# A change to a kernel

A Trainium2 kernel in Tile for eight cores. Each change is traced through the code before it is run; then its result is given, and at the end why.

## The inputs

From the reference program:

~~~python
D_MODEL = 1024
BATCH = 1
SEQ = 2048
DEPTH = 1
CHUNK = 64
Q_BLOCK = 2 * CHUNK
CONV_WIDTH = 31
D_CONV = D_MODEL // 2
SB_HEADS = 8
SB_HEAD_DIM = 64
D_SB = SB_HEADS * SB_HEAD_DIM
EPS = 1e-6
IN_SIZES = (2 * D_CONV, D_CONV, D_SB, D_SB, D_SB, D_SB, D_MODEL, D_MODEL)
D_IN = sum(IN_SIZES)
IN_SPLITS = tuple(int(i) for i in np.cumsum(IN_SIZES)[:-1])
kernel_name = "hybrid_conformer_conv_stickbreaking_gated"
_drawn_inputs = setup_float32
def setup_float32(seed: int = 0) -> dict:
    key = jax.random.key(0)
    ks = jax.random.split(key, 16)
    f32 = jnp.float32
    x = jax.random.normal(ks[0], (BATCH, SEQ, D_MODEL), f32)
    c = jax.random.normal(ks[1], (BATCH, D_MODEL), f32)
    w_ada = jax.random.normal(ks[2], (DEPTH, D_MODEL, 3 * D_MODEL), f32) * (0.1 * D_MODEL ** -0.5)
    b_small = 0.02 * jax.random.normal(ks[3], (DEPTH, 3 * D_MODEL), f32)
    b_ada = b_small + jnp.concatenate(
        [jnp.zeros((DEPTH, 2 * D_MODEL), f32), jnp.ones((DEPTH, D_MODEL), f32)], axis=-1)
    norm_g = 1.0 + 0.02 * jax.random.normal(ks[4], (DEPTH, D_MODEL), f32)
    w_in = jax.random.normal(ks[5], (DEPTH, D_MODEL, D_IN), f32) * D_MODEL ** -0.5
    q_gain = 1.0 + 0.02 * jax.random.normal(ks[6], (DEPTH, SB_HEAD_DIM), f32)
    k_gain = 1.0 + 0.02 * jax.random.normal(ks[7], (DEPTH, SB_HEAD_DIM), f32)
    w_dw = jax.random.normal(ks[8], (DEPTH, CONV_WIDTH, D_CONV), f32) * CONV_WIDTH ** -0.5
    b_dw = 0.02 * jax.random.normal(ks[9], (DEPTH, D_CONV), f32)
    ln_g = 1.0 + 0.02 * jax.random.normal(ks[10], (DEPTH, D_CONV), f32)
    ln_b = 0.02 * jax.random.normal(ks[11], (DEPTH, D_CONV), f32)
    w_conv_out = jax.random.normal(ks[12], (DEPTH, D_CONV, D_MODEL), f32) * D_CONV ** -0.5
    w_sb_out = jax.random.normal(ks[13], (DEPTH, D_SB, D_MODEL), f32) * D_SB ** -0.5
    w_out = jax.random.normal(ks[14], (DEPTH, D_MODEL, D_MODEL), f32) * D_MODEL ** -0.5
    return {"x": x, "c": c, "w_ada": w_ada, "b_ada": b_ada, "norm_g": norm_g, "w_in": w_in,
            "q_gain": q_gain, "k_gain": k_gain, "w_dw": w_dw, "b_dw": b_dw, "ln_g": ln_g,
            "ln_b": ln_b, "w_conv_out": w_conv_out, "w_sb_out": w_sb_out, "w_out": w_out}
def setup_float32(seed=0):
    import zlib
    import numpy as np
    out = dict(_drawn_inputs(seed))
    spreads = {}
    factors = {'norm_g': 6.537, 'q_gain': 8.0, 'k_gain': 8.0, 'b_dw': 7.866, 'ln_g': 8.0, 'ln_b': 8.0}
    for name, (base, spread) in spreads.items():
        noise = np.random.default_rng([zlib.crc32(name.encode()), seed]).standard_normal(out[name].shape)
        drawn = base * np.exp(spread * noise) if base else spread * noise
        out[name] = __import__('jax').numpy.asarray(drawn.astype(out[name].dtype))
    for name, factor in factors.items():
        out[name] = (out[name] * factor).astype(out[name].dtype)
    return out
def setup_inputs():
    return {k: jnp.asarray(v).astype(jnp.bfloat16) for k, v in setup_float32(0).items()}
~~~

## The kernel

This version passes the check below. Lines that stand in the diff are not repeated here, as marked.

~~~python
# ... lines 1 to 5 stand in the diff
BF = mybir.dt.bfloat16
# ... lines 7 to 12 stand in the diff
def input_shard_spec():
    cores = ("core_a", "core_b", "hbm")
    return {
        "w_ada": (None, None, cores),
        "b_ada": (None, cores),
    }
def _consts():
    eye = np.eye(128, dtype=np.float32)
# ... lines 21 to 106 stand in the diff
        DVE.tensor_mul(cact[:], csg[:], cc[:])
# ... lines 108 to 114 stand in the diff
            (sem,) = col.sems
            inc = col.remote_dma_broadcast_einops(
                mod24[:],
                modr[:].rearrange("o (j e) -> o j e", e=128),
                remote_sem=sem,
# ... lines 120 to 214 stand in the diff
                    PE.matmul(
                        vps[:, i, :],
                        lhsT=wqkv[:, k, 1024 + 128 * m : 1152 + 128 * m],
                        rhs=hrev(k),
# ... lines 219 to 256 stand in the diff
            for k in range(8):
                PE.matmul(
                    b_ps[:], lhsT=wglu[:, k, 512 + 128 * t : 640 + 128 * t], rhs=hT[:, k, :], start=k == 0, stop=k == 7
# ... lines 260 to 289 stand in the diff
                proj256(m_ps[:, i, :], wm, 256 * hp + 128 * i)
            ACT.activation(sm[:, 2 * hp : 2 * hp + 2, :], m_ps[:], ACTF.Sigmoid)
        uc = pl.tile([128, 4, 256], F32, name="uc")
        ucb = pl.tile([128, 4, 256], BF, name="ucb")
        def conv(t):
            c_ps = mm.tile([128, 2, 128], F32, name="c_ps", tag="mm")
            uv = u[:, t, :].rearrange("p (a c) -> p a c", a=2)
# ... lines 297 to 304 stand in the diff
            for t in range(4):
                PE.matmul(mean[:], lhsT=on512, rhs=ucb[:, t, :], start=t == 0, stop=t == 3)
            xsq = pl.tile([128, 4, 256], BF, name="xsq")
            for t in range(4):
                DVE.tensor_sub(uc[:, t, :], uc[:, t, :], mean[:])
                ACT.activation(xsq[:, t, :], uc[:, t, :], ACTF.Square)
            var = mm.tile([128, 256], F32, name="var", tag="mm")
# ... lines 312 to 320 stand in the diff
                ACT.activation(
                    sl[:], uc[:, t, :], ACTF.Sigmoid, scale=cols[:, 12 + t : 13 + t], bias=cols[:, 16 + t : 17 + t]
                )
                DVE.tensor_scalar(
                    uc[:, t, :], uc[:, t, :], cols[:, 12 + t : 13 + t], cols[:, 16 + t : 17 + t], op0=ALU.mult, op1=ALU.add
# ... lines 326 to 349 stand in the diff
                    j = 16 + 4 * q + i
                    PE.matmul(
                        g_ps[:, 128 * i : 128 * i + 128],
                        lhsT=ef[0:24, j : j + 1].broadcast_to([24, 128]),
                        rhs=mod24[:],
# ... lines 355 to 373 stand in the diff
            POOL.memset(s[:, 0:1], 1.0)
            for c in range(0, nb, 4):
                n = min(4, nb - c)
# ... lines 377 to 389 stand in the diff
            POOL.tensor_sub(w[:, 0:n0], s[:, 0:n0], s[:, 1 : 1 + n0])
            o_ps = op_.tile([128, 64], F32, name="o_ps", tag="o")
            for c in range(0, nb, 8):
                n = min(8, nb - c)
                tp = tpp.tile([128, 1024], BF, name="wt_ps", tag="tp")
                for i in range(n):
# ... lines 396 to 404 stand in the diff
                        o_ps[:],
                        lhsT=wt[:, 128 * i : 128 * i + 128],
                        rhs=vsb[:, T - b, :],
                        start=b == 0,
                        stop=b == nb - 1,
                    )
            ob = pl.tile([128, 64], BF, name="ob", tag="ob", bufs=2)
            DVE.tensor_copy(ob[:], o_ps[:])
            ot = op_.tile([64, 128], BF, name="ot", tag="o")
            PE.transpose(ot[:], ob[:], rev)
            DVE.tensor_copy(osend[T // 8][:, T % 8, :], ot[:])
        late = {}
        def open_late():
            t = pw.tile([128, 16384], BF, name="late", tag="slotm")
            late["fall"] = t[:, 0:8192].rearrange("p (r d) -> p r d", r=8)
            late["fin"] = [t[:, 8192:9216], t[:, 9216:10240]]
            late["orecv"] = [t[0:64, 10240 + 1024 * i : 11264 + 1024 * i].rearrange("p (r d) -> p r d", r=8) for i in range(2)]
# ... lines 422 to 435 stand in the diff
            for b in range(2):
                DVE.tensor_mul(og[64 * b : 64 * b + 64], orv[:, :, b, :], gv[:, :, b, ts_])
            yT = late["yT"][a]
            fin = late["fin"][a]
            fall = late["fall"]
            for q in range(2):
                y_ps = mm.tile([128, 4, 128], F32, name="yb_ps", tag="mm")
                for i in range(4):
                    c0 = 512 * q + 128 * i
                    for k in range(4):
                        PE.matmul(
                            y_ps[:, i, :], lhsT=wsb[:, k, c0 : c0 + 128], rhs=og[:, k, :], start=k == 0, stop=k == 3
                        )
                tmp = pl.tile([128, 4, 128], F32, name="ytmp", tag="ytmp", bufs=2)
                DVE.tensor_mul(tmp[:], y_ps[:], sm[:, 8 + 4 * q : 12 + 4 * q, ts_])
                DVE.tensor_add(yT[:, 4 * q : 4 * q + 4, :], tmp[:], yam[:, 4 * q : 4 * q + 4, ts_])
            for q in range(2):
                f_ps = mm.tile([128, 512], F32, name="f_ps", tag="mm")
                qs = slice(512 * q, 512 * q + 512)
                PE.matmul(f_ps[:], lhsT=eye, rhs=xt[:, a, qs], start=True, stop=False)
                for k in range(8):
                    PE.matmul(f_ps[:], lhsT=yT[:, k, :], rhs=wo[:, k, qs], start=False, stop=k == 7)
                if q == 0:
                    ACT.copy(fin[:, qs], f_ps[:])
                else:
# ... lines 461 to 511 stand in the diff
~~~

## The check

Each version is built for the chip and then run in the instruction-level simulator with its race detector on. The run must end, and the outputs must be finite and agree with the reference within bounds. A version can fail by a data race, a semaphore race, a deadlock, NaN or inf, wrong values, a read of memory that it has not written, or a refusal by the build. The simulator fills memory that was never written with NaN and refuses most reads of bytes that still belong to an earlier tile. Tile gives a tile its slot at its first write; tiles of one tag take their slots in the order in which the code first writes them, while other ready work may be reordered; a deadlock over slots is found when the kernel is built.

## Change 1, to the kernel above

~~~diff
--- before.py
+++ after.py
@@ -1,5 +1,6 @@
 import numpy as np
 import ml_dtypes
+from contextlib import ExitStack
 import concourse.bass as bass
 import concourse.tile as tile
 from concourse import mybir
@@ -7,6 +8,7 @@
 F32 = mybir.dt.float32
 ACTF = mybir.ActivationFunctionType
 ALU = mybir.AluOpType
+AX = mybir.AxisListType
 EPS = 1e-6
 NC = 8
 GROUPS = [list(range(NC))]
@@ -21,86 +23,67 @@
     rev = eye[::-1].copy()
     a = np.arange(128)
     mask = np.where(a[None, :] > a[:, None], 0.0, -30000.0).astype(np.float32)
-    bd = np.zeros((128, 128), np.float32)
-    bd[:64, :64] = 1.0 / 64
-    bd[64:, 64:] = 1.0 / 64
     ones = np.full((128, 128), 1.0 / 512, np.float32)
-    return np.concatenate([eye, rev, mask, bd, ones], axis=1).astype(ml_dtypes.bfloat16)
+    return np.concatenate([eye, rev, mask, ones], axis=1).astype(ml_dtypes.bfloat16)
 def kernel(tc, ins, outs):
     nc = tc.nc
     PE, ACT, DVE, POOL, SP = nc.tensor, nc.scalar, nc.vector, nc.gpsimd, nc.sync
     out = outs[0]
-    x = ins["x"][0].rearrange("(n h) d -> n h d", h=32)
+    x32 = ins["x"][0].rearrange("(n h) d -> n h d", h=32)
+    x128 = ins["x"][0].rearrange("(n h) d -> n h d", h=128)
     w_in = ins["w_in"][0].rearrange("(k p) n -> p k n", p=128)
     consts = nc.inline_tensor(_consts(), name="kconsts")
-    eyef = nc.inline_tensor(np.eye(128, dtype=np.float32), name="keyef")
+    eyef = nc.inline_tensor(np.eye(24, dtype=np.float32), name="keyef")
     flags = np.ones((NC, 128, 1), np.float32)
     flags[0] = 0.0
     flagt = nc.inline_tensor(flags, name="kflags")
-    pid = SP.partition_id()
-    from contextlib import ExitStack
-    es = ExitStack()
-    with es:
+    with ExitStack() as es:
         pw = es.enter_context(tc.sbuf_pool(name="pw", bufs=1))
         mm = es.enter_context(tc.psum_pool(name="mm", bufs=2))
-        xt = pw.tile([128, 2, 1024], BF, name="xt")
-        xh = pw.tile([64, 1024], BF, name="xh")
-        x128 = ins["x"][0].rearrange("(n h) d -> n h d", h=128)
-        SP.dma_start(out=xt[:, 0, :], in_=x128[bass.ds(pid, 1), :, :].rearrange("a p d -> (a p) d"))
-        SP.dma_start(out=xt[:, 1, :], in_=x128[bass.ds(pid + 8, 1), :, :].rearrange("a p d -> (a p) d"))
         early = tc.sbuf_pool(name="early", bufs=1)
         pe_ = early.__enter__()
+        cc = pe_.tile([128, 8], BF, name="cc")
+        ACT.dma_start(out=cc[:], in_=ins["c"][0].rearrange("(p k) -> p k", k=8))
         wada = pe_.tile([128, 8, 384], BF, name="wada")
-        SP.dma_start(out=wada[:], in_=ins["w_ada"][0].rearrange("(p k) n -> p k n", k=8))
-        cc = pe_.tile([128, 8], BF, name="cc")
-        POOL.dma_start(out=cc[:], in_=ins["c"][0].rearrange("(p k) -> p k", k=8))
+        wa = ins["w_ada"][0].rearrange("(p k) n -> p k n", k=8)
+        for h in range(2):
+            ACT.dma_start(out=wada[:, 4 * h : 4 * h + 4, :], in_=wa[:, 4 * h : 4 * h + 4, :])
         bada = pe_.tile([1, 384], BF, name="bada")
-        POOL.dma_start(out=bada[:], in_=ins["b_ada"][:, :])
-        SP.dma_start(
-            out=xh[0:32, :], in_=x[bass.ds((pid * 4 + 63) % 64, 1), :, :].rearrange("a p d -> (a p) d")
-        )
-        SP.dma_start(out=xh[32:64, :], in_=x[bass.ds(pid * 4 + 31, 1), :, :].rearrange("a p d -> (a p) d"))
-        kc = pw.tile([128, 640], BF, name="kc")
-        POOL.dma_start(out=kc[:], in_=consts[:, :])
+        ACT.dma_start(out=bada[:], in_=ins["b_ada"][:, :])
+        kc = pw.tile([128, 512], BF, name="kc")
+        ACT.dma_start(out=kc[:], in_=consts[:, :])
         eye = kc[:, 0:128]
         rev = kc[:, 128:256]
         maskb = kc[:, 256:384]
-        bd64 = kc[:, 384:512]
-        on512 = kc[:, 512:640]
-        ef = pw.tile([128, 128], F32, name="ef")
+        on512 = kc[:, 384:512]
+        pid = SP.partition_id()
+        xt = pw.tile([128, 2, 1024], BF, name="xt")
+        xh = pe_.tile([64, 1024], BF, name="xh")
+        SP.dma_start(out=xt[:, 0, :], in_=x128[bass.ds(pid, 1), :, :].rearrange("a p d -> (a p) d"))
+        SP.dma_start(out=xt[:, 1, :], in_=x128[bass.ds(pid + 8, 1), :, :].rearrange("a p d -> (a p) d"))
+        rows = pe_.tile([22, 128], BF, name="rows")
+        ef = pw.tile([24, 24], F32, name="ef")
+        POOL.dma_start(out=rows[0:8, :], in_=ins["norm_g"][0].rearrange("(a b) -> a b", b=128))
         POOL.dma_start(out=ef[:], in_=eyef[:, :])
-        flag = pw.tile([128, 1], F32, name="flag")
-        SP.dma_start(out=flag[:], in_=flagt[bass.ds(pid, 1), :, :].rearrange("a p d -> (a p) d"))
-        rows = pe_.tile([22, 128], BF, name="rows")
-        POOL.dma_start(out=rows[0:8, :], in_=ins["norm_g"][0].rearrange("(a b) -> a b", b=128))
+        POOL.dma_start(out=rows[20:21, 0:64], in_=ins["q_gain"][:, :])
+        POOL.dma_start(out=rows[21:22, 0:64], in_=ins["k_gain"][:, :])
+        POOL.dma_start(out=rows[20:21, 64:128], in_=ins["q_gain"][:, :])
+        POOL.dma_start(out=rows[21:22, 64:128], in_=ins["k_gain"][:, :])
         POOL.dma_start(out=rows[8:12, :], in_=ins["b_dw"][0].rearrange("(a b) -> a b", b=128))
         POOL.dma_start(out=rows[12:16, :], in_=ins["ln_g"][0].rearrange("(a b) -> a b", b=128))
-        POOL.dma_start(out=rows[16:20, :], in_=ins["ln_b"][0].rearrange("(a b) -> a b", b=128))
-        POOL.dma_start(out=rows[20:21, 0:64], in_=ins["q_gain"][:, :])
-        POOL.dma_start(out=rows[20:21, 64:128], in_=ins["q_gain"][:, :])
-        POOL.dma_start(out=rows[21:22, 0:64], in_=ins["k_gain"][:, :])
-        POOL.dma_start(out=rows[21:22, 64:128], in_=ins["k_gain"][:, :])
         wdwr = pe_.tile([31, 512], BF, name="wdwr")
-        POOL.dma_start(out=wdwr[:], in_=ins["w_dw"][0])
-        wqkv = pe_.tile([128, 8, 1536], BF, name="wqkv")
-        for k in range(8):
-            SP.dma_start(out=wqkv[:, k, :], in_=w_in[:, k, 1536:3072])
-        wglu = pw.tile([128, 8, 1024], BF, name="wglu", tag="slotg")
-        for k in range(0, 8, 2):
-            SP.dma_start(out=wglu[:, k : k + 2, :], in_=w_in[:, k : k + 2, 0:1024])
-        wga = pw.tile([128, 8, 512], BF, name="wga")
-        SP.dma_start(out=wga[:], in_=w_in[:, :, 1024:1536])
-        wgb = pw.tile([128, 8, 512], BF, name="wgb")
-        SP.dma_start(out=wgb[:], in_=w_in[:, :, 3072:3584])
-        wm = pw.tile([128, 8, 2048], BF, name="wm", tag="slotm")
-        for k in range(8):
-            SP.dma_start(out=wm[:, k, :], in_=w_in[:, k, 3584:5632])
-        wco = pw.tile([128, 4, 1024], BF, name="wco")
-        SP.dma_start(out=wco[:], in_=ins["w_conv_out"][0].rearrange("(k p) n -> p k n", p=128))
-        wsb = pw.tile([128, 4, 1024], BF, name="wsb")
-        SP.dma_start(out=wsb[:], in_=ins["w_sb_out"][0].rearrange("(k p) n -> p k n", p=128))
+        ACT.dma_start(out=rows[16:20, :], in_=ins["ln_b"][0].rearrange("(a b) -> a b", b=128))
+        ACT.dma_start(out=wdwr[:], in_=ins["w_dw"][0])
+        wqkv = pw.tile([128, 8, 1536], BF, name="wqkv", tag="slotm")
+        modr = pe_.tile([1, 384], F32, name="modr")
+        for k in range(2):
+            SP.dma_start(out=wqkv[:, k, 0:1024], in_=w_in[:, k, 1536:2560])
         p1 = tc.psum_pool(name="p1", bufs=1)
         pp = p1.__enter__()
+        epst = pw.tile([128, 1], F32, name="epst")
+        DVE.memset(epst[:], EPS)
+        zero = pw.tile([128, 1], F32, name="zero")
+        DVE.memset(zero[:], 0.0)
         csg = pe_.tile([128, 8], F32, name="csg")
         ACT.activation(csg[:], cc[:], ACTF.Sigmoid)
         cact = pe_.tile([128, 8], BF, name="cact")
@@ -108,7 +91,6 @@
         mod_ps = mm.tile([1, 384], F32, name="mod_ps", tag="mm")
         for k in range(8):
             PE.matmul(mod_ps[:], lhsT=cact[:, k : k + 1], rhs=wada[:, k, :], start=k == 0, stop=k == 7)
-        modr = pe_.tile([1, 384], F32, name="modr")
         DVE.tensor_add(modr[:], mod_ps[:], bada[:])
         mod24 = pw.tile([24, 128], F32, name="mod24")
         with tc.collective(replica_groups=GROUPS, shared_outs=[mod24[:]], sems=1) as col:
@@ -120,95 +102,127 @@
                 repeat="R o j e -> S (R j o) e",
             )
             col.wait_inc(sem, inc, acquire=[mod24[:]])
+        DVE.tensor_copy(
+            wqkv[0:1, 2:8, 0:1].rearrange("p k o -> p (k o)"), modr[0:1, 0:6]
+        )
+        for k in range(2, 8):
+            SP.dma_start(out=wqkv[:, k, 0:1024], in_=w_in[:, k, 1536:2560])
+        SP.dma_start(
+            out=xh[0:32, :], in_=x32[bass.ds((pid * 4 + 63) % 64, 1), :, :].rearrange("a p d -> (a p) d")
+        )
+        SP.dma_start(out=xh[32:64, :], in_=x32[bass.ds(pid * 4 + 31, 1), :, :].rearrange("a p d -> (a p) d"))
+        flag = pw.tile([128, 1], F32, name="flag")
+        SP.dma_start(out=flag[:], in_=flagt[bass.ds(pid, 1), :, :].rearrange("a p d -> (a p) d"))
+        for k in range(0, 8, 2):
+            SP.dma_start(out=wqkv[:, k : k + 2, 1024:1536], in_=w_in[:, k : k + 2, 2560:3072])
+        wglu = pw.tile([128, 8, 1024], BF, name="wglu", tag="slotg")
+        for k in range(8):
+            SP.dma_start(out=wglu[:, k, :], in_=w_in[:, k, 0:1024])
+        wga = pw.tile([128, 8, 512], BF, name="wga")
+        for k in range(0, 8, 2):
+            SP.dma_start(out=wga[:, k : k + 2, :], in_=w_in[:, k : k + 2, 1024:1536])
+        sq = pe_.tile([128, 1024], F32, name="sq")
+        ss = pe_.tile([128, 3], F32, name="ss")
+        DVE.memset(ss[:], 1024.0)
+        rs0 = pe_.tile([128, 3], F32, name="rs0")
+        rs = pe_.tile([128, 3], F32, name="rs")
+        dhi = pe_.tile([128, 3, 128], BF, name="dhi")
+        dlo = pe_.tile([128, 3, 128], BF, name="dlo")
+        def scale_diag(a):
+            ACT.activation(rs0[:, a : a + 1], ss[:, a : a + 1], ACTF.Sqrt, scale=1.0 / 1024, bias=epst[:])
+            DVE.reciprocal(rs[:, a : a + 1], rs0[:, a : a + 1])
+            DVE.tensor_scalar(dhi[:, a, :], eye, rs[:, a : a + 1], None, op0=ALU.mult)
+            DVE.scalar_tensor_tensor(
+                dlo[:, a, :], eye, rs[:, a : a + 1], dhi[:, a, :], op0=ALU.mult, op1=ALU.subtract
+            )
+        for a in range(2):
+            ACT.activation(sq[:], xt[:, a, :], ACTF.Square, accum_out=ss[:, a : a + 1])
+        for a in range(2):
+            scale_diag(a)
+        hT = pw.tile([128, 8, 320], BF, name="hT")
+        xps = []
+        for q in range(4):
+            xp = pp.tile([128, 2, 256], F32, name="xp", tag="x", bufs=4)
+            xps.append(xp)
+            for i in range(2):
+                j = 2 * q + i
+                for a in range(2):
+                    o_ = xp[:, i, 128 * a : 128 * a + 128]
+                    lw = xt[:, a, 128 * j : 128 * j + 128]
+                    PE.matmul(o_, lhsT=lw, rhs=dhi[:, a, :], start=True, stop=False)
+                    PE.matmul(o_, lhsT=lw, rhs=dlo[:, a, :], start=False, stop=True)
         rps = mm.tile([128, 22], BF, name="rps", tag="mm")
         PE.transpose(rps[:], rows[:], eye[0:22, 0:22])
         cols = pw.tile([128, 22], F32, name="cols")
         DVE.tensor_copy(cols[:], rps[:])
-        dps = mm.tile([128, 4, 32], BF, name="dps", tag="mm")
-        for t in range(4):
-            PE.transpose(dps[:, t, 0:31], wdwr[:, 128 * t : 128 * t + 128], eye[0:31, 0:31])
-        wdwT = pw.tile([128, 4, 31], F32, name="wdwT")
-        DVE.tensor_copy(wdwT[:], dps[:, :, 0:31])
         gain = pw.tile([128, 1], F32, name="gain")
         DVE.tensor_scalar(gain[:], cols[:, 20:21], cols[:, 21:22], 0.125, op0=ALU.mult, op1=ALU.mult)
-        sq = pe_.tile([128, 1024], F32, name="sq")
-        ss = pe_.tile([128, 3], F32, name="ss")
-        DVE.memset(ss[:], 1.0)
-        ACT.activation(sq[:], xt[:, 0, :], ACTF.Square, accum_out=ss[:, 0:1])
-        ACT.activation(sq[:], xt[:, 1, :], ACTF.Square, accum_out=ss[:, 1:2])
-        ACT.activation(sq[0:64, :], xh[:], ACTF.Square, accum_out=ss[0:64, 2:3])
-        ms = pe_.tile([128, 3], F32, name="ms")
-        DVE.tensor_scalar(ms[:], ss[:], 1.0 / 1024, EPS, op0=ALU.mult, op1=ALU.add)
-        rs0 = pe_.tile([128, 3], F32, name="rs0")
-        ACT.activation(rs0[:], ms[:], ACTF.Ln)
-        rs = pe_.tile([128, 3], F32, name="rs")
-        ACT.activation(rs[:], rs0[:], ACTF.Exp, scale=-0.5)
-        xn = pe_.tile([128, 3, 1024], BF, name="xn")
-        DVE.tensor_scalar(xn[0:64, 2, :], xh[:], rs[0:64, 2:3], None, op0=ALU.mult)
-        for a in range(2):
-            DVE.tensor_scalar(xn[:, a, :], xt[:, a, :], rs[:, a : a + 1], None, op0=ALU.mult)
-        hT = pw.tile([128, 8, 320], BF, name="hT")
-        tps = []
-        for q in range(3):
-            tp = pp.tile([128, 3, 320], BF, name=f"tp{q}")
-            tps.append(tp)
-        for j in range(8):
-            tp = tps[j // 3][:, j % 3, :]
-            js = slice(128 * j, 128 * j + 128)
-            for a in range(2):
-                PE.transpose(tp[:, 128 * a : 128 * a + 128], xn[:, a, js], eye)
-            PE.transpose(tp[:, 256:320], xn[0:64, 2, js], eye[0:64, 0:64])
         mps = mm.tile([128, 24], F32, name="mps", tag="mm")
-        PE.transpose(mps[:], mod24[:], ef[0:24, 0:24])
+        PE.transpose(mps[:], mod24[:], ef[:])
         gs = pw.tile([128, 8], F32, name="gs")
         shf = pw.tile([128, 8], F32, name="shf")
+        DVE.scalar_tensor_tensor(gs[:], mps[:, 8:16], 1.0, cols[:, 0:8], op0=ALU.add, op1=ALU.mult)
         DVE.tensor_copy(shf[:], mps[:, 0:8])
-        DVE.scalar_tensor_tensor(gs[:], mps[:, 8:16], 1.0, cols[:, 0:8], op0=ALU.add, op1=ALU.mult)
+        def modulate(eng, o_, i_, j):
+            if eng is DVE:
+                DVE.tensor_scalar(o_, i_, gs[:, j : j + 1], shf[:, j : j + 1], op0=ALU.mult, op1=ALU.add)
+            else:
+                ACT.activation(o_, i_, ACTF.Identity, bias=shf[:, j : j + 1], scale=gs[:, j : j + 1])
         for j in range(8):
-            tp = tps[j // 3][:, j % 3, :]
-            main_o = hT[:, j, :].rearrange("p (a c) -> p a c", a=2)
-            eng = DVE if j % 2 == 0 else ACT
-            for o_, i_ in (
-                (main_o[:, :, 32:160], tp[:, 0:256].rearrange("p (a c) -> p a c", a=2)),
-                (main_o[:, :, 0:32], tp[:, 256:320].rearrange("p (a c) -> p a c", a=2)),
-            ):
-                if eng is DVE:
-                    DVE.tensor_scalar(o_, i_, gs[:, j : j + 1], shf[:, j : j + 1], op0=ALU.mult, op1=ALU.add)
-                else:
-                    ACT.activation(o_, i_, ACTF.Identity, bias=shf[:, j : j + 1], scale=gs[:, j : j + 1])
+            main_o = hT[:, j, :].rearrange("p (a c) -> p a c", a=2)[:, :, 32:160]
+            modulate(
+                (DVE, ACT)[j % 2], main_o, xps[j // 2][:, j % 2, :].rearrange("p (a c) -> p a c", a=2), j
+            )
         def hrev(j):
             return hT[:, j, :].rearrange("p (a c) -> p a c", a=2)[:, :, 159:31:-1]
+        def hone(j, a):
+            return hT[:, j, 160 * a + 32 : 160 * a + 160]
         def hfwd(j):
             return hT[:, j, :].rearrange("p (a c) -> p a c", a=2)[:, :, 32:160]
-        snd = pe_.tile([64, 8, 6, 128], BF, name="snd")
-        epst = pw.tile([128, 1], F32, name="epst")
-        DVE.memset(epst[:], EPS)
-        zero = pw.tile([128, 1], F32, name="zero")
-        DVE.memset(zero[:], 0.0)
-        for hp in range(4):
-            qk = pp.tile([128, 2, 256], F32, name="qk", tag="qk", bufs=2)
+        snd = pe_.tile([64, 8, 4, 128], BF, name="snd")
+        sndv = pe_.tile([64, 8, 2, 128], BF, name="sndv")
+        for a in range(2):
             for i in range(2):
+                qk = pp.tile([128, 512], F32, name="qk", tag="x", bufs=4)
                 for k in range(8):
-                    lw = wqkv[:, k, 512 * i + 128 * hp : 512 * i + 128 * hp + 128]
-                    PE.matmul(qk[:, i, :], lhsT=lw, rhs=hrev(k), start=k == 0, stop=k == 7)
-            sqk = pe_.tile([128, 512], BF, name="sqk", tag="sqk", bufs=2)
-            ACT.activation(sqk[:], qk[:].rearrange("p a b -> p (a b)"), ACTF.Square)
-            sps = pp.tile([128, 512], F32, name="sps", tag="sps", bufs=1)
-            PE.matmul(sps[:], lhsT=bd64, rhs=sqk[:], start=True, stop=True)
-            y0 = pe_.tile([128, 512], F32, name="y0", tag="y0", bufs=2)
-            ACT.activation(y0[:], sps[:], ACTF.Ln, bias=epst[:])
-            y1 = pe_.tile([128, 512], F32, name="y1", tag="y1", bufs=2)
-            ACT.activation(y1[:], y0[:], ACTF.Exp, scale=-0.5)
-            y1v = y1[:].rearrange("p (a b) -> p a b", a=2)
-            sv = snd[:, 2 * hp : 2 * hp + 2, :, :].rearrange("p h c t -> p h (c t)")
-            for e in range(2):
-                es_ = slice(64 * e, 64 * e + 64)
-                DVE.scalar_tensor_tensor(
-                    sv[:, e, 0:256], qk[es_, 0, :], gain[es_, :], y1v[es_, 0, :], op0=ALU.mult, op1=ALU.mult
-                )
-                DVE.tensor_mul(sv[:, e, 256:512], qk[es_, 1, :], y1v[es_, 1, :])
+                    PE.matmul(
+                        qk[:], lhsT=hone(k, a), rhs=wqkv[:, k, 512 * i : 512 * i + 512], start=k == 0, stop=k == 7
+                    )
+                qk3 = qk[:].rearrange("p (h d) -> p h d", d=64)
+                sqk = pe_.tile([128, 512], F32, name="sqk", tag="sqk", bufs=2)
+                ACT.activation(sqk[:], qk[:], ACTF.Square)
+                s8 = pe_.tile([128, 8], F32, name="s8", tag="s8", bufs=2)
+                DVE.tensor_reduce(s8[:], sqk[:].rearrange("p (h d) -> p h d", d=64), axis=AX.X, op=ALU.add)
+                r8 = pe_.tile([128, 8], F32, name="r8", tag="r8", bufs=2)
+                ACT.activation(r8[:], s8[:], ACTF.Sqrt, scale=1.0 / 64, bias=epst[:])
+                i8 = pe_.tile([128, 8], F32, name="i8", tag="i8", bufs=2)
+                DVE.reciprocal(i8[:], r8[:])
+                qn = pe_.tile([128, 8, 64], BF, name="qn", tag="qn", bufs=2)
+                DVE.tensor_mul(qn[:], qk3, i8[:].unsqueeze(2).broadcast_to([128, 8, 64]))
+                tq = pp.tile([128, 4, 128], BF, name="tq", tag="t", bufs=2)
+                for hp in range(4):
+                    PE.transpose(
+                        tq[:, hp, :], qn[:, 2 * hp : 2 * hp + 2, :].rearrange("p h d -> p (h d)"), rev
+                    )
+                sv = snd[:, :, 2 * i + a, :].rearrange("p (m b) t -> p m b t", b=2)
+                if i == 0:
+                    DVE.tensor_scalar(sv[:, :, 0, :], tq[0:64], gain[0:64, :], None, op0=ALU.mult)
+                    ACT.activation(sv[:, :, 1, :], tq[64:128], ACTF.Copy, scale=gain[64:128, :])
+                else:
+                    DVE.tensor_copy(sv[:, :, 0, :], tq[0:64])
+                    ACT.copy(sv[:, :, 1, :], tq[64:128])
+        rcv = pw.tile([64, 8, 4, 128], BF, name="rcv")
+        rcvv = pw.tile([64, 8, 2, 128], BF, name="rcvv")
+        def exchange(dst, src):
+            with tc.collective(replica_groups=GROUPS, shared_outs=[dst], sems=1) as col:
+                (sem,) = col.sems
+                inc = col.remote_dma_broadcast_einops(dst, src, remote_sem=sem, rearrange="R p S f -> S p R f")
+                col.wait_inc(sem, inc, acquire=[dst])
+        exchange(
+            rcv[:].rearrange("p r c t -> p r (c t)"), snd[:].rearrange("p r c t -> p r (c t)")
+        )
         for hp in range(2):
-            vps = pp.tile([128, 2, 256], F32, name="vps", tag="qk", bufs=2)
+            vps = mm.tile([128, 2, 256], F32, name="vps", tag="mm")
             for i in range(2):
                 m = 2 * hp + i
                 for k in range(8):
@@ -219,38 +233,61 @@
                         start=k == 0,
                         stop=k == 7,
                     )
-            sv = snd[:, 4 * hp : 4 * hp + 4, :, :].rearrange("p (m a) c t -> p m a (c t)", a=2)
-            DVE.tensor_copy(sv[:, :, 0, 512:768], vps[0:64])
-            ACT.copy(sv[:, :, 1, 512:768], vps[64:128])
-        rcv = pw.tile([64, 8, 6, 128], BF, name="rcv")
-        with tc.collective(replica_groups=GROUPS, shared_outs=[rcv[:]], sems=1) as col:
-            (sem,) = col.sems
-            inc = col.remote_dma_broadcast_einops(
-                rcv[:].rearrange("p r c t -> p r (c t)"),
-                snd[:].rearrange("p r c t -> p r (c t)"),
-                remote_sem=sem,
-                rearrange="R p S f -> S p R f",
-            )
-            col.wait_inc(sem, inc, acquire=[rcv[:]])
+            sv = sndv[:, 4 * hp : 4 * hp + 4, :, :].rearrange("p (m a) c t -> p m a (c t)", a=2)
+            DVE.tensor_copy(sv[:, :, 0, :], vps[0:64])
+            ACT.copy(sv[:, :, 1, :], vps[64:128])
+        exchange(
+            rcvv[:].rearrange("p r c t -> p r (c t)"), sndv[:].rearrange("p r c t -> p r (c t)")
+        )
+        wgb = pw.tile([128, 8, 512], BF, name="wgb")
+        DVE.tensor_copy(wgb[0:1, 0:8, 0:1].rearrange("p k o -> p (k o)"), sndv[0:1, 0, 0, 0:8])
+        for k in range(0, 8, 2):
+            SP.dma_start(out=wgb[:, k : k + 2, :], in_=w_in[:, k : k + 2, 3072:3584])
+        wm = pw.tile([128, 8, 2048], BF, name="wm", tag="slotm")
+        for k in range(8):
+            SP.dma_start(out=wm[:, k, :], in_=w_in[:, k, 3584:5632])
+        wco = pw.tile([128, 4, 1024], BF, name="wco")
+        SP.dma_start(out=wco[:], in_=ins["w_conv_out"][0].rearrange("(k p) n -> p k n", p=128))
+        wsb = pw.tile([128, 4, 1024], BF, name="wsb")
+        SP.dma_start(out=wsb[:], in_=ins["w_sb_out"][0].rearrange("(k p) n -> p k n", p=128))
+        ACT.activation(sq[0:64, :], xh[:], ACTF.Square, accum_out=ss[0:64, 2:3])
+        scale_diag(2)
+        hps = pp.tile([128, 8, 64], F32, name="hps", tag="x", bufs=4)
+        for j in range(8):
+            lw = xh[:, 128 * j : 128 * j + 128]
+            PE.matmul(hps[:, j, :], lhsT=lw, rhs=dhi[0:64, 2, 0:64], start=True, stop=False)
+            PE.matmul(hps[:, j, :], lhsT=lw, rhs=dlo[0:64, 2, 0:64], start=False, stop=True)
+        for j in range(8):
+            halo_o = hT[:, j, :].rearrange("p (a c) -> p a c", a=2)[:, :, 0:32]
+            modulate((DVE, ACT)[j % 2], halo_o, hps[:, j, :].rearrange("p (a c) -> p a c", a=2), j)
+        dps = pp.tile([128, 4, 32], BF, name="dps", tag="t", bufs=2)
+        for t in range(4):
+            PE.transpose(dps[:, t, 0:31], wdwr[:, 128 * t : 128 * t + 128], eye[0:31, 0:31])
+        wdwT = pw.tile([128, 4, 31], F32, name="wdwT")
+        DVE.tensor_copy(wdwT[:], dps[:, :, 0:31])
+        wdwB = pw.tile([128, 4, 31], BF, name="wdwB")
+        DVE.tensor_copy(wdwB[:], dps[:, :, 0:31])
         p1.__exit__(None, None, None)
         early.__exit__(None, None, None)
         pl = es.enter_context(tc.sbuf_pool(name="pl", bufs=1))
         zp = es.enter_context(tc.psum_pool(name="zp", bufs=3))
         tpp = es.enter_context(tc.psum_pool(name="tpp", bufs=2))
         op_ = es.enter_context(tc.psum_pool(name="op", bufs=1))
-        u = pl.tile([128, 4, 320], BF, name="u")
-        ga = pl.tile([128, 4, 256], BF, name="ga")
-        gb = pl.tile([64, 8, 256], BF, name="gb")
-        sm = pl.tile([128, 16, 256], BF, name="sm")
+        u = pw.tile([128, 4, 320], BF, name="u")
+        ga = pw.tile([128, 4, 256], BF, name="ga")
+        gb = pw.tile([64, 8, 256], BF, name="gb")
+        sm = pw.tile([128, 16, 256], BF, name="sm")
+        yam = pw.tile([128, 8, 256], BF, name="yam")
         vsb = pl.tile([128, 16, 64], BF, name="vsb")
-        yam = pl.tile([128, 8, 256], BF, name="yam")
         diags = {}
-        def build_diag(t):
+        def build_diag(t, eng):
             d = pl.tile([128, 31, 128], BF, name="diag", tag="diag", bufs=2)
             diags[t] = d
-            for j in range(31):
-                e = DVE if t < 2 else POOL
-                e.tensor_scalar(d[:, j, :], eye, wdwT[:, t, j : j + 1], None, op0=ALU.mult)
+            eng.tensor_mul(
+                d[:],
+                eye.unsqueeze(1).broadcast_to([128, 31, 128]),
+                wdwB[:, t, :].unsqueeze(2).broadcast_to([128, 31, 128]),
+            )
         def glu(t):
             a_ps = mm.tile([128, 320], F32, name="a_ps", tag="mm")
             b_ps = mm.tile([128, 320], F32, name="b_ps", tag="mm")
@@ -260,30 +297,28 @@
                 )
             for k in range(8):
                 PE.matmul(a_ps[:], lhsT=wglu[:, k, 128 * t : 128 * t + 128], rhs=hT[:, k, :], start=k == 0, stop=k == 7)
-            sg = pl.tile([128, 320], F32, name="sg", tag="sg", bufs=2)
+            sg = pw.tile([128, 320], F32, name="sg", tag="sg", bufs=1)
             ACT.activation(sg[:], b_ps[:], ACTF.Sigmoid)
             DVE.tensor_mul(u[:, t, :], a_ps[:], sg[:])
             DVE.tensor_scalar(u[:, t, 0:32], u[:, t, 0:32], flag[:], None, op0=ALU.mult)
         def proj256(ps, w, c0):
             for k in range(8):
                 PE.matmul(ps, lhsT=w[:, k, c0 : c0 + 128], rhs=hfwd(k), start=k == 0, stop=k == 7)
-        def gates():
-            for hp in range(2):
-                g_ps = mm.tile([128, 2, 256], F32, name="g_ps", tag="mm")
-                for i in range(2):
-                    proj256(g_ps[:, i, :], wga, 256 * hp + 128 * i)
-                sg = pl.tile([128, 2, 256], F32, name="sgg", tag="sgg", bufs=2)
-                ACT.activation(sg[:], g_ps[:], ACTF.Sigmoid)
-                DVE.tensor_mul(ga[:, 2 * hp : 2 * hp + 2, :], g_ps[:], sg[:])
-            for hp in range(2):
-                g_ps = mm.tile([128, 2, 256], F32, name="g_ps", tag="mm")
-                for i in range(2):
-                    proj256(g_ps[:, i, :], wgb, 256 * hp + 128 * i)
-                sg = pl.tile([128, 2, 256], F32, name="sgg", tag="sgg", bufs=2)
-                ACT.activation(sg[:], g_ps[:], ACTF.Sigmoid)
-                gv = gb[:, 4 * hp : 4 * hp + 4, :].rearrange("p (m a) t -> p m a t", a=2)
-                DVE.tensor_mul(gv[:, :, 0, :], g_ps[0:64], sg[0:64])
-                DVE.tensor_mul(gv[:, :, 1, :], g_ps[64:128], sg[64:128])
+        def gate(w, hp):
+            g_ps = mm.tile([128, 2, 256], F32, name="g_ps", tag="mm")
+            for i in range(2):
+                proj256(g_ps[:, i, :], w, 256 * hp + 128 * i)
+            sg = pw.tile([128, 2, 256], F32, name="sgg", tag="sgg", bufs=1)
+            ACT.activation(sg[:], g_ps[:], ACTF.Sigmoid)
+            return g_ps, sg
+        def gate_a(hp):
+            g_ps, sg = gate(wga, hp)
+            DVE.tensor_mul(ga[:, 2 * hp : 2 * hp + 2, :], g_ps[:], sg[:])
+        def gate_b(hp):
+            g_ps, sg = gate(wgb, hp)
+            gv = gb[:, 4 * hp : 4 * hp + 4, :].rearrange("p (m a) t -> p m a t", a=2)
+            DVE.tensor_mul(gv[:, :, 0, :], g_ps[0:64], sg[0:64])
+            DVE.tensor_mul(gv[:, :, 1, :], g_ps[64:128], sg[64:128])
         def mgate(hp):
             m_ps = mm.tile([128, 2, 256], F32, name="m_ps", tag="mm")
             for i in range(2):
@@ -297,8 +332,19 @@
             for j in range(31):
                 PE.matmul(c_ps[:], lhsT=diags[t][:, j, :], rhs=uv[:, :, j + 2 : j + 130], start=j == 0, stop=j == 30)
             cv = c_ps[:].rearrange("p a c -> p (a c)")
-            DVE.tensor_scalar(uc[:, t, :], cv, cols[:, 8 + t : 9 + t], None, op0=ALU.add)
-            ACT.activation(ucb[:, t, :], cv, ACTF.Identity, bias=cols[:, 8 + t : 9 + t])
+            ACT.activation(uc[:, t, :], cv, ACTF.Identity, bias=cols[:, 8 + t : 9 + t])
+            ACT.activation(ucb[:, t, :], uc[:, t, :], ACTF.Copy)
+        def conv_dve(t, j0, j1):
+            uv = u[:, t, :].rearrange("p (a c) -> p a c", a=2)
+            ucv = uc[:, t, :].rearrange("p (a c) -> p a c", a=2)
+            for j in range(j0, j1):
+                src = uv[:, :, j + 2 : j + 130]
+                if j == 0:
+                    DVE.tensor_scalar(ucv, src, wdwT[:, t, 0:1], cols[:, 8 + t : 9 + t], op0=ALU.mult, op1=ALU.add)
+                else:
+                    DVE.scalar_tensor_tensor(ucv, src, wdwT[:, t, j : j + 1], ucv, op0=ALU.mult, op1=ALU.add)
+            if j1 == 31:
+                ACT.activation(ucb[:, t, :], uc[:, t, :], ACTF.Copy)
         u3 = pl.tile([128, 4, 256], BF, name="u3")
         def lnorm():
             mean = mm.tile([128, 256], F32, name="mean", tag="mm")
@@ -312,9 +358,9 @@
             for t in range(4):
                 PE.matmul(var[:], lhsT=on512, rhs=xsq[:, t, :], start=t == 0, stop=t == 3)
             r0 = pl.tile([128, 256], F32, name="r0")
-            ACT.activation(r0[:], var[:], ACTF.Ln, bias=epst[:])
+            ACT.activation(r0[:], var[:], ACTF.Sqrt, bias=epst[:])
             r1 = pl.tile([128, 256], F32, name="r1")
-            ACT.activation(r1[:], r0[:], ACTF.Exp, scale=-0.5)
+            DVE.reciprocal(r1[:], r0[:])
             for t in range(4):
                 DVE.tensor_mul(uc[:, t, :], uc[:, t, :], r1[:])
                 sl = pl.tile([128, 256], F32, name="sl", tag="sl", bufs=2)
@@ -326,24 +372,24 @@
                 )
                 DVE.tensor_mul(sl[:], sl[:], ga[:, t, :])
                 DVE.tensor_mul(u3[:, t, :], uc[:, t, :], sl[:])
-        def ya():
-            for cp in range(4):
-                y_ps = mm.tile([128, 2, 256], F32, name="y_ps", tag="mm")
-                for i in range(2):
-                    c0 = 256 * cp + 128 * i
-                    for k in range(4):
-                        PE.matmul(
-                            y_ps[:, i, :], lhsT=wco[:, k, c0 : c0 + 128], rhs=u3[:, k, :], start=k == 0, stop=k == 3
-                        )
-                DVE.tensor_mul(yam[:, 2 * cp : 2 * cp + 2, :], y_ps[:], sm[:, 2 * cp : 2 * cp + 2, :])
-        wo = pw.tile([128, 8, 1024], BF, name="wo", tag="slotg")
-        for k in range(0, 8, 2):
-            SP.dma_start(
-                out=wo[:, k : k + 2, :],
-                in_=ins["w_out"][0].rearrange("(k p) n -> p k n", p=128)[:, k : k + 2, :],
-            )
+        def ya(cp):
+            y_ps = mm.tile([128, 2, 256], F32, name="y_ps", tag="mm")
+            for i in range(2):
+                c0 = 256 * cp + 128 * i
+                for k in range(4):
+                    PE.matmul(y_ps[:, i, :], lhsT=wco[:, k, c0 : c0 + 128], rhs=u3[:, k, :], start=k == 0, stop=k == 3)
+            DVE.tensor_mul(yam[:, 2 * cp : 2 * cp + 2, :], y_ps[:], sm[:, 2 * cp : 2 * cp + 2, :])
+        wo_ = {}
+        def load_wo():
+            wo = pw.tile([128, 8, 1024], BF, name="wo", tag="slotg")
+            wo_[0] = wo
+            for k in range(0, 8, 2):
+                SP.dma_start(
+                    out=wo[:, k : k + 2, :],
+                    in_=ins["w_out"][0].rearrange("(k p) n -> p k n", p=128)[:, k : k + 2, :],
+                )
         gbc = pl.tile([128, 1024], F32, name="gbc")
-        def gate_wout():
+        def gate_bc():
             for q in range(2):
                 g_ps = mm.tile([128, 512], F32, name="gb_ps", tag="mm")
                 for i in range(4):
@@ -355,19 +401,21 @@
                         start=True,
                         stop=True,
                     )
-                DVE.tensor_copy(gbc[:, 512 * q : 512 * q + 512], g_ps[:])
-            for k in range(8):
-                POOL.tensor_mul(wo[:, k, :], wo[:, k, :], gbc[:])
+                ACT.copy(gbc[:, 512 * q : 512 * q + 512], g_ps[:])
+        def gate_wout(k0, k1):
+            for k in range(k0, k1):
+                POOL.tensor_mul(wo_[0][:, k, :], wo_[0][:, k, :], gbc[:])
         def kcol(t):
             return rcv[:, t % 8, 2 + t // 8, :]
         def vtrans():
             v_ps = tpp.tile([128, 16, 64], BF, name="v_ps", tag="tp")
             for t in range(16):
-                PE.transpose(v_ps[:, t, :], rcv[:, t % 8, 4 + t // 8, :], eye[0:64, 0:64])
+                PE.transpose(v_ps[:, t, :], rcvv[:, t % 8, t // 8, :], eye[0:64, 0:64])
             DVE.tensor_copy(vsb[:], v_ps[:])
         osend = [pl.tile([64, 8, 128], BF, name=f"os{i}") for i in range(2)]
         def qtile(T):
             nb = T + 1
+            n0 = 128 * nb
             s = pl.tile([128, 2049], F32, name="s", tag="s", bufs=2)
             w = pl.tile([128, 2048], BF, name="w", tag="w", bufs=2)
             qv = rcv[:, T % 8, T // 8, :]
@@ -377,13 +425,10 @@
                 z = zp.tile([128, 512], F32, name="z", tag="z")
                 for i in range(n):
                     b = c + i
-                    PE.matmul(
-                        z[:, 128 * i : 128 * i + 128], lhsT=qv, rhs=kcol(T - b), start=True, stop=b != 0
-                    )
+                    PE.matmul(z[:, 128 * i : 128 * i + 128], lhsT=qv, rhs=kcol(T - b), start=True, stop=b != 0)
                     if b == 0:
                         PE.matmul(z[:, 0:128], lhsT=eye, rhs=maskb, start=False, stop=True)
                 ACT.activation(s[:, 1 + 128 * c : 1 + 128 * (c + n)], z[:, 0 : 128 * n], ACTF.Sigmoid, scale=-1.0)
-            n0 = 128 * nb
             DVE.tensor_tensor_scan(
                 s[:, 1 : 1 + n0], s[:, 1 : 1 + n0], zero[:].broadcast_to([128, n0]), 1.0, op0=ALU.mult, op1=ALU.max
             )
@@ -396,9 +441,9 @@
                     PE.transpose(tp[:, 128 * i : 128 * i + 128], w[:, 128 * (c + i) : 128 * (c + i) + 128], eye)
                 wt = pl.tile([128, 1024], BF, name="wt", tag="wt", bufs=2)
                 if (c // 8) % 2 == 0:
+                    ACT.copy(wt[:, 0 : 128 * n], tp[:, 0 : 128 * n])
+                else:
                     DVE.tensor_copy(wt[:, 0 : 128 * n], tp[:, 0 : 128 * n])
-                else:
-                    ACT.copy(wt[:, 0 : 128 * n], tp[:, 0 : 128 * n])
                 for i in range(n):
                     b = c + i
                     PE.matmul(
@@ -422,14 +467,10 @@
             late["yT"] = [t[:, 12288 + 1024 * i : 13312 + 1024 * i].rearrange("p (r d) -> p r d", r=8) for i in range(2)]
             late["og"] = [t[:, 14336 + 512 * i : 14848 + 512 * i].rearrange("p (r d) -> p r d", r=4) for i in range(2)]
         def send_o(a):
-            with tc.collective(replica_groups=GROUPS, shared_outs=[late["orecv"][a]], sems=1) as col:
-                (sem,) = col.sems
-                inc = col.remote_dma_broadcast_einops(
-                    late["orecv"][a], osend[a][:], remote_sem=sem, rearrange="R p S f -> S p R f"
-                )
-                col.wait_inc(sem, inc, acquire=[late["orecv"][a]])
+            exchange(late["orecv"][a], osend[a][:])
         def final(a):
             ts_ = slice(128 * a, 128 * a + 128)
+            wo = wo_[0]
             og = late["og"][a]
             orv = late["orecv"][a].rearrange("p (m b) t -> p m b t", b=2)
             gv = gb[:].rearrange("p (m b) t -> p m b t", b=2)
@@ -461,51 +502,67 @@
                     DVE.tensor_copy(fin[:, qs], f_ps[:])
             with tc.collective(replica_groups=GROUPS, shared_outs=[fall], sems=1) as col:
                 (sem,) = col.sems
-                inc = col.remote_dma_broadcast_einops(
-                    fall, fin, remote_sem=sem, repeat="R p f -> S p R f"
-                )
+                inc = col.remote_dma_broadcast_einops(fall, fin, remote_sem=sem, repeat="R p f -> S p R f")
                 col.wait_inc(sem, inc, acquire=[fall])
             for r in range(0, 8, 4):
                 SP.dma_start(
                     out=out[0, 1024 * a + 128 * r : 1024 * a + 128 * r + 512, :].rearrange("(r p) d -> p r d", p=128),
                     in_=fall[:, r : r + 4, :],
                 )
-        build_diag(0)
-        build_diag(1)
+        build_diag(0, DVE)
+        build_diag(1, POOL)
         glu(0)
         glu(1)
+        qtile(15)
+        glu(2)
         vtrans()
-        qtile(0)
-        glu(2)
-        qtile(1)
         glu(3)
-        qtile(2)
-        gates()
-        for T in range(3, 8):
-            qtile(T)
-            mgate(T - 3)
+        qtile(14)
+        gate_a(0)
+        gate_a(1)
+        load_wo()
+        conv_dve(3, 0, 8)
+        qtile(13)
         conv(0)
+        conv_dve(3, 8, 16)
+        qtile(12)
+        conv(1)
+        build_diag(2, DVE)
+        conv_dve(3, 16, 24)
+        qtile(11)
+        gate_b(0)
+        gate_b(1)
+        conv_dve(3, 24, 31)
+        conv(2)
+        qtile(10)
+        gate_bc()
+        lnorm()
+        mgate(0)
+        mgate(1)
+        qtile(9)
+        mgate(2)
+        mgate(3)
+        qtile(8)
+        mgate(4)
         mgate(5)
+        qtile(7)
         mgate(6)
         mgate(7)
         open_late()
-        build_diag(2)
+        qtile(6)
+        send_o(1)
+        gate_wout(0, 4)
+        ya(0)
+        ya(1)
+        qtile(5)
+        gate_wout(4, 8)
+        ya(2)
+        ya(3)
+        qtile(4)
+        qtile(3)
+        qtile(2)
+        qtile(1)
+        qtile(0)
         send_o(0)
-        gate_wout()
-        qtile(8)
-        conv(1)
-        build_diag(3)
-        qtile(9)
-        qtile(10)
-        conv(2)
-        qtile(11)
-        conv(3)
-        lnorm()
-        qtile(12)
-        ya()
-        qtile(13)
+        final(1)
         final(0)
-        qtile(14)
-        qtile(15)
-        send_o(1)
-        final(1)
~~~

### Trace

1. The diff, hunk by hunk.
 - Imports: `ExitStack` moves up and `AX` is new.
 - Constants: `bd64` goes, `kc` shrinks to 512 columns, `ef` to [24, 24].
 - Loads: `cc`, `wada`, `bada`, `kc` move to the ACT queue. `wqkv` moves into pool `pw`, tag `slotm`, loaded in pieces. `xh` moves to `pe_`.
 - After the mod24 collective: a DVE copy into `wqkv`, then the remaining loads.
 - Norm: diagonals `dhi`/`dlo` and matmuls into `xps` (tag `x`, bufs 4) replace `xn` and its transposes.
 - Q/K: token-major projection, `tensor_reduce`, transposes into `tq` (tag `t`, bufs 2).
 - Exchange: `rcv` for q/k, `rcvv` for v.
 - Later: `wgb`, `wm`, `wco`, `wsb` load after the exchanges, and the halo is handled afterwards.
 - Main phase: `u`, `ga`, `gb`, `sm`, `yam` move to `pw`; `build_diag` becomes a broadcast product; `conv_dve`, `load_wo` and `gate_bc` are new; the ACT/DVE choice for `wt` swaps.
 - Schedule: `qtile` runs 15 down to 0, `vtrans()` moves, `send_o(1)` precedes `send_o(0)`.

2. Constants. `np.concatenate([eye, rev, mask, ones], axis=1)` gives 4 × 128 = 512 columns, equal to `kc`. `on512 = kc[:, 384:512]` is the fourth block. `ef[:]` at [24, 24] serves `lhsT=ef[0:24, j : j + 1]` with j = 16 + 4q + i, at most 23. In range.

3. `rows`: rows 0:8, 8:12, 12:16, 16:20 and both halves of 20 and 21 are each written before the transpose of all 22 rows. Complete.

4. `wqkv` pieces. k = 0, 1 columns 0:1024 load first. `DVE.tensor_copy(wqkv[0:1, 2:8, 0:1]..., modr[0:1, 0:6])` writes six elements, then k = 2 to 7 load over them; the write-after-write order is Tile's to keep. Columns 1024:1536 load in four pairs. Sources 1536:2560 and 2560:3072 are q, k and v by `IN_SIZES`. All 8 × 1536 elements have a writer before the projections.

5. PSUM in the first phase: `mm` 2 banks, tag `x` 4, tag `t` 2, in all 8. `xp` is 2 × 256 × 4 = 2048 bytes, `hps` 8 × 64 × 4 = 2048, `qk` 2048, each one bank. In `xp`, every pair of matmuls opens with `start=True` and closes before the next opens. Could a later start damage an earlier group? The Trainium skill, on PSUM, says that `first_mm` clears bits and not data, and the earlier groups are finished. Closed. In the second phase 2 + 3 + 2 + 1 = 8 banks, as before.

6. Norm algebra. `lhsT=xt[:, a, 128j:...]` against a diagonal gives x transposed and scaled per token, in the layout [feature, token] that `modulate` expects. `ss` is preset to 1024.0, so rows 64:128 of column 2 have a finite root, and `hps` uses only `dhi[0:64, 2, 0:64]` and `dlo[0:64, 2, 0:64]`. The halo columns 0:32 of `hT` are written before `glu` reads all 320. Sound.

7. Q/K indices. For i = 0, a = 0, `snd[:, :, 0, :]`; for i = 0, a = 1, index 1; for i = 1, a = 1, index 3. `kcol` reads `2 + t // 8` and `qv` reads `T // 8`, matching. `rev` in the transposes reverses tokens as `hrev` did for q and k, and `hrev` still does for v. `tq[0:64]` is [64, 4, 128] and `sv[:, :, 0, :]` is [64, 4, 128]. Matching.

8. Slots. Tag `slotm`: `wqkv`, then `wm`, then `late`. The `wm` loads wait for the v projection, whose weight loads stand earlier on SP, so no cycle arises. `late` is first written by `send_o(1)`, after `mgate(7)`. Tag `slotg`: `wo` is first written in `load_wo()`, after `glu(3)`. Tag `mm` never needs more than two live tiles: `glu` holds `a_ps` and `b_ps`, `lnorm` `mean` then `var`. No cycle seen.

9. Space in the second phase, roughly. `pw`: slots 32768 + 16384, weights `wga`, `wgb`, `wco`, `wsb` 32768, `xt` 4096, `hT` 5120, `rcv` and `rcvv` 12288, `u`, `ga`, `gb`, `sm`, `yam` 20992, `sg` and `sgg` 3328, small tiles about 3000, near 131000. `pl`: diag 15872, `s` 16400, `w` 8192, the rest about 33000, near 73500. About 204500 against the about 208 KiB that the Trainium skill's SBUF page gives as usable. It fits by some 8 KB.

10. The order of the main phase. Printed: `build_diag(0, DVE)`, `build_diag(1, POOL)`, `glu(0)`, `glu(1)`, `qtile(15)`, `glu(2)`, `vtrans()`, `glu(3)`, `qtile(14)`. Who writes `vsb` before its first read? It is created as `vsb = pl.tile([128, 16, 64], BF, name="vsb")`, and the only printed write is `DVE.tensor_copy(vsb[:], v_ps[:])` inside `vtrans()`. `qtile(15)` contains `rhs=vsb[:, T - b, :]` with b from 0 to 15, thus slots 15, 14, down to 0: all of the tile.

11. Can the scheduler place `vtrans` ahead of it? Dependencies follow code order: the matmul read is traced first, the copy second, so the copy becomes a write after a read and must follow it. No earlier write exists for the read to depend on. In the version before, `vtrans()` stood before `qtile(0)`, so every read had its writer. Now all 16 value matmuls of `qtile(15)` read a tile that nothing has written. Its bytes are fresh or hold remains of the `early` pool's tiles. This is certain on every schedule.

12. The remaining places, briefly. `osend[1]` is filled by T = 15 to 8 before `send_o(1)`, `osend[0]` by T = 7 to 0 before `send_o(0)`. `conv_dve(3, ...)` covers taps 0 to 30 in 0:8, 8:16, 16:24, 24:31 and writes `ucb` at the end, before `lnorm()`. `gate_wout` covers k 0 to 7 after `gate_bc()`. `ya(0)` to `ya(3)` run before `final(1)`. These hold.

13. Weighing. The fault met first is the read of `vsb` in `qtile(15)` ahead of `vtrans()`. It does not depend on timing, and the check refuses such a read before any NaN could reach an output. The forecast is a read of memory that was never written.

Verdict before the run: it reads memory that it has not written, or goes out of bounds (chance of passing: 3 in 100).

### Result

The version read memory that it had not written, or went out of bounds.

~~~text
concourse.bass_interp.WorkerFailure: Worker process crashed during simulation: 1 (exit code 1), 2 (exit code 1), 3 (exit code 1), 4 (exit code 1), 5 (exit code 1), 6 (exit code 1), 7 (exit code 1), 8 (exit code 1)
Worker 1 raised RuntimeError: Attempt to read data for sbuf tensor vsb_496 (id: 71) accessed memory that's potentially conflicting with
- wada_105 (line 47, id: 7)
(The other workers' errors are in this exception's `raised`, and on stderr.)
~~~

## Trying a fix

Steps 10 and 11 of the trace found this fault: qtile(15) is written before vtrans(), the only writer of vsb. The message agrees: tensor vsb_496 (id 71) had not yet been written where it was read, so its bytes still counted as wada_105 (id 7).

~~~diff
--- before.py
+++ after.py
@@ -514,7 +514,7 @@
         glu(0)
         glu(1)
+        vtrans()
         qtile(15)
         glu(2)
-        vtrans()
         glu(3)
         qtile(14)
~~~

The copy into all 16 blocks of vsb now precedes every value matmul, so each read depends on a write, and that write takes over the bytes of wada. v_ps fills one 2048-byte buffer of tag tp, is read by that copy and then freed, so neither the PSUM total nor the SBUF total grows. All later users keep their order. What remains is a fault in the long rewrite that the crash hid; the other printed first reads all have earlier writers. Chance of passing: 85 in 100.

The patched version passed the check.

The run confirms that writing `vsb` before `qtile(15)` is enough for the check. The patched version was not run on a chip. The patch cures the fault and keeps the descending schedule. The other hunks passed together, and none was tested alone.

## Why change 1 failed

Tile takes dependencies in the order in which the code is traced. Outside a run-time loop, a write traced after a read of the same bytes is ordered behind it and can never supply it. That a tile takes its slot at its first write comes from the check's description. Before the change, `vtrans()` stood ahead of `qtile(0)`, the first attention tile. A chip would be harmed: the value matmuls would use stale bytes instead of v, so the attention output of tile 15 would be wrong (not run).

The trace in hindsight. Steps 10 and 11 decided it, and both hold. Step 11 left open whether the bytes were fresh or remains of the `early` pool's tiles; the message settles it as the second. Step 9 is a sum in rounded bytes, and the patched version, which builds with the same tiles, shows that the space suffices. Steps 5 to 8 and 12 found no further fault, and the patched version passes with the lines they examined unchanged.

To carry over. When a change reorders calls of helper functions that share a tile through a closure, list for each read of a tile the calls that write the bytes it reads, and check that they stand before the call that reads them. The same holds for any reordered lines, with or without helper functions.
